# A change to a kernel

A Trainium2 kernel in Tile. Each change is traced through the code before it is run; then its result is given, and at the end why.

## The inputs

From the reference program:

~~~python
D_MODEL = 2048
BATCH = 1
SEQ = 256
DEPTH = 1
W_RWKV = D_MODEL // 4
HEAD_DIM_RWKV = 64
N_HEADS_RWKV = W_RWKV // HEAD_DIM_RWKV
LORA_DECAY = 64
LORA_ICLR = 64
LORA_VRES = 32
LORA_GATE = 128
RWKV_GN_EPS = 64e-5
W_GDN = D_MODEL // 4
HEAD_DIM_GDN = 128
N_HEADS_GDN = W_GDN // HEAD_DIM_GDN
CONV_WIDTH = 4
GDN_CHUNK = 64
W_DIFF = D_MODEL // 2
HEAD_DIM_DIFF = 64
N_HEADS_DIFF = W_DIFF // (2 * HEAD_DIM_DIFF)
Q_BLOCK = 128
RWKV_COLS = 3 * W_RWKV + LORA_DECAY + LORA_ICLR + LORA_GATE
GDN_COLS = 4 * W_GDN + 2 * N_HEADS_GDN
DIFF_COLS = 3 * W_DIFF
N_IN = RWKV_COLS + GDN_COLS + DIFF_COLS
MIX_WIDTH = W_RWKV + W_GDN + W_DIFF
FFN_HIDDEN = -(-8 * D_MODEL // (3 * 256)) * 256
NORM_EPS = 1e-6
kernel_name = "hybrid_rwkv7_gdn_diffattn_block"
_first_inputs = setup_inputs
_narrow_inputs = setup_inputs
~~~

The reference program's inputs, by name, type and shape:

~~~text
x: float32 [1, 256, 2048]
attn_norm_w: float32 [1, 2048]
w_in: float32 [1, 2048, 6920]
w_vres_a: float32 [0, 2048, 32]
mu_rwkv: float32 [1, 1792]
mu_vres: float32 [0, 32]
rwkv_w0: float32 [1, 512]
rwkv_w_lora_b: float32 [1, 64, 512]
rwkv_a0: float32 [1, 512]
rwkv_a_lora_b: float32 [1, 64, 512]
rwkv_g_lora_b: float32 [1, 128, 512]
rwkv_v0: float32 [0, 512]
rwkv_v_lora_b: float32 [0, 32, 512]
rwkv_k_k: float32 [1, 512]
rwkv_k_a: float32 [1, 512]
rwkv_r_k: float32 [1, 8, 64]
rwkv_ln_w: float32 [1, 512]
rwkv_ln_b: float32 [1, 512]
gdn_conv_w: float32 [1, 4, 1536]
gdn_A_log: float32 [1, 4]
gdn_dt_bias: float32 [1, 4]
gdn_norm_w: float32 [1, 128]
diff_q_norm_w: float32 [1, 64]
diff_k_norm_w: float32 [1, 64]
diff_lambda_q1: float32 [1, 64]
diff_lambda_k1: float32 [1, 64]
diff_lambda_q2: float32 [1, 64]
diff_lambda_k2: float32 [1, 64]
diff_subln_w: float32 [1, 128]
w_out: float32 [1, 2048, 2048]
ffn_norm_w: float32 [1, 2048]
w_ffn_in: float32 [1, 2048, 11264]
w_ffn_out: float32 [1, 5632, 2048]
~~~

## The kernel

This version passes the check below. Parts that the changes do not touch are left out, as marked.

~~~python
from contextlib import ExitStack
import numpy as np
import concourse.bass as bass
import concourse.tile as tile
from concourse import mybir
F32 = mybir.dt.float32
F32R = mybir.dt.float32r
AF = mybir.ActivationFunctionType
ALU = mybir.AluOpType
AX = mybir.AxisListType
PSUM = bass.MemoryType.PSUM
P = 128
T = 256
D = 2048
KT = D // P
H_RW, N_RW = 8, 64
H_G = 4
H_D = 8
FFN = 5632
NH = FFN // P
COL_RW = 0
COL_G = 1792
COL_D = 3848
EPS = 1e-6
GN_EPS = 64e-5
CDEC = float(np.exp(-0.5))
OSPLIT = 8
TOKB = 4
NORM_AT = 8
AY = 2
WARM = 5
FIRST = 8
FAR = 8
START = ((0, 1), (1, 1)) + tuple((k, 2) for k in range(2, 16, 2))
SET_NLE = "natural_log_exp_and_others"
SET_SIG = "sigmoid_and_others"
SET_SILU = "silu_and_others"
VCOLS = {}
def _vec_layout():
    off = 0
    for name, n in (
        ("attn_w", 16), ("ffn_w", 16), ("mu", 14), ("w0", 4), ("a0", 4), ("k_k", 4), ("k_a", 4),
        ("r_k", 4), ("ln_w", 4), ("ln_b", 4), ("conv", 48), ("qn", 1), ("kn", 1), ("gn", 1),
        ("sub", 1), ("lq1", 1), ("lk1", 1), ("lq2", 1), ("lk2", 1), ("alog", 4), ("dtb", 4),
    ):
        VCOLS[name] = (off, n)
        off += n
    return off
NV = _vec_layout()
CCOLS = {}
def _constants():
    parts = []
    off = 0
    def add(name, a):
        nonlocal off
        CCOLS[name] = (off, a.shape[1])
        off += a.shape[1]
        parts.append(a.astype(np.float32))
    i = np.arange(P)
    add("ident", np.eye(P))
    add("blk", (i[:, None] // 64 == i[None, :] // 64) * 1.0)
    add("triu", (i[:, None] <= i[None, :]) * 1.0)
    s = i % 64
    t = np.arange(64)
    add("maskA", np.concatenate([(s[:, None] <= t[None, :]) * 1.0, (s[:, None] < t[None, :]) * 1.0], 1))
    add("maskG", np.where(i[:, None] <= i[None, :], 0.0, -30000.0))
    add("maskD", np.concatenate([np.zeros((P, P)), np.where(i[None, :] <= i[:, None], 0.0, -1e30)], 1))
    add("ones", np.ones((P, P)))
    sc = np.ones((P, T))
    sc[:, ::64] = 0.0
    add("scan", sc)
    add("eps", np.tile(np.array([[EPS, GN_EPS, np.log(P ** -0.5)]]), (P, 1)))
    return np.ascontiguousarray(np.concatenate(parts, 1))
CONST = _constants()
EYE32 = np.ascontiguousarray(np.tile(np.eye(32, dtype=np.float32).reshape(1, 32, 32), (64, 1, 1)))
class Acts:
    def __init__(self, tc):
        self.tc, self.nc = tc, tc.nc
        self.cur, self.pre, self.members = None, None, []
    def _dep(self, frm, to):
        self.tc.add_manual_dep(
            frm, to.name,
            mybir.DependencyInfo(mybir.DependencyClass.NoSync, mybir.DependencyReason.DATA),
            reason="table window")
    def window(self, name):
        if name == self.cur:
            return
        ins = self.nc.scalar.preload_act_table_set(name)
        ins = getattr(ins, "ins", ins)
        for m in self.members:
            self._dep(ins, m)
        if self.pre is not None:
            self._dep(ins, self.pre)
        self.cur, self.pre, self.members = name, ins, []
    def __call__(self, out, in_, func, **kw):
        r = self.nc.scalar.activation(out, in_, func, **kw)
        i = getattr(r, "ins", r)
        self._dep(i, self.pre)
        self.members.append(i)
        return r
def trunk(tc, A, out, dbg=None):
    nc = tc.nc
    V, S, G, TE = nc.vector, nc.scalar, nc.gpsimd, nc.tensor
    act = Acts(tc)
    def show(name, ap):
        if dbg is not None:
            dbg(tc, name, ap)
    def pool(name, bufs=1, side="left", space=None):
        kw = {} if space is None else {"space": space}
        if space is None:
            kw["side"] = side
        cm = tc.tile_pool(name=name, bufs=bufs, **kw)
        return cm, cm.__enter__()
    def close(cm):
        cm.__exit__(None, None, None)
    cm_const, pc = pool("const")
    cm_mm, mm_pool = pool("mm", 4, space=PSUM)
    cm_rwp, rw_ps = pool("rwps", 2, space=PSUM)
    cm_gdp, gd_ps = pool("gdps", 2, space=PSUM)
    uid = [0]
    def nm(s):
        uid[0] += 1
        return f"{s}_{uid[0]}"
    def mmbank():
        return mm_pool.tile([P, 512], F32, tag="mm", name=nm("mm"))
    def rwbank():
        return rw_ps.tile([P, 512], F32, tag="rw", name=nm("rw"))
    def gdbank():
        return gd_ps.tile([P, 512], F32, tag="gd", name=nm("gd"))
    tog = [0]
    def anybank():
        tog[0] ^= 1
        return rwbank() if tog[0] else gdbank()
    cst = pc.tile([P, CONST.shape[1]], F32, name="cst")
    vec = pc.tile([P, NV], F32, name="vec")
    def C(name):
        o, n = CCOLS[name]
        return cst[:, o:o + n]
    def vcol(name, j=0, n=1):
        o, _ = VCOLS[name]
        return vec[:, o + j:o + j + n]
    ident = C("ident")
    eps_c = C("eps")[:, 0:1]
    gneps_c = C("eps")[:, 1:2]
    lnsc_c = C("eps")[:, 2:3]
    lora = pc.tile([P, 512], F32, name="lora")
    glora = pc.tile([P, 512], F32, name="glora")
    drv = pc.tile([P, 64], F32, name="drv")
    omu, oka, qw8, sw8, nlam, negA = (drv[:, 0:14], drv[:, 14:18], drv[:, 18:19], drv[:, 19:20],
                                      drv[:, 20:21], drv[:, 21:25])
    lamt = drv[:, 25:29]
    ab = drv[:, 32:48].rearrange("p (c k) -> p c k", k=8)
    ones1 = pc.tile([P, P], F32R, name="ones1")
    rst = pc.tile([P, 12], F32, name="rst")
    rs1, lnr1, rsq64, ss2, rs2 = rst[:, 0:2], rst[:, 2:4], rst[:, 4:6], rst[:, 6:8], rst[:, 8:10]
    ssq = pc.tile([P, 8], F32, name="ssq")
    cm_raw, p_raw = pool("raw", 4)
    cm_hi, p_hi = pool("hi", 4)
    cm_lo, p_lo = pool("lo", 4)
    LA = 3
    units = []
    def unit(w, cols, k0, nk):
        wv = w.rearrange("(k p) c -> p k c", p=P)
        units.append(([wv[:, k0:k0 + nk, c:c + n] for c, n in cols], nk, [n for _, n in cols]))
        return len(units) - 1
    raws, staged = {}, {}
    state = {"fetched": 0, "next": 0}
    def fetch_upto(i):
        while state["fetched"] <= min(i, len(units) - 1):
            u = state["fetched"]
            srcs, nk, ns = units[u]
            n = sum(ns)
            if u < 2 * len(START):
                raw = p_x.tile([P, 1024], F32, tag="raw", name=nm("raw"), bufs=FIRST + 1)
            elif u >= plan["far"]:
                raw = pf.tile([P, 1024], F32, tag="raw", name=nm("raw"), bufs=FAR + 1)
            else:
                raw = p_raw.tile([P, 1024], F32, tag="raw", name=nm("raw"))
            r = raws[u] = raw[:, :nk * n]
            o = 0
            for src, n_ in zip(srcs, ns):
                nc.sync.dma_start(r.rearrange("p (k c) -> p k c", c=n)[:, :, o:o + n_], src)
                o += n_
            state["fetched"] += 1
    def stage_upto(i):
        fetch_upto(min(i + FIRST - LA, 2 * len(START) - 1))
        fetch_upto(i + FAR - LA if i >= plan["far"] else i)
        while state["next"] <= min(i, len(units) - 1):
            u = state["next"]
            srcs, nk, ns = units[u]
            n = sum(ns)
            hi = p_hi.tile([P, 1024], F32R, tag="hi", name=nm("hi"))
            lo = p_lo.tile([P, 1024], F32R, tag="lo", name=nm("lo"))
            r, h, l = raws.pop(u), hi[:, :nk * n], lo[:, :nk * n]
            S.copy(h, r)
            V.tensor_tensor(l, r, h.bitcast(F32), op=ALU.subtract)
            staged[u] = (h.rearrange("p (k c) -> p k c", c=n), l.rearrange("p (k c) -> p k c", c=n))
            state["next"] += 1
    def take(u):
        stage_upto(u + LA)
        return staged.pop(u)
    w_in, w_out, w_fi, w_fo = A["w_in"], A["w_out"], A["w_ffn_in"], A["w_ffn_out"]
    def chunk(w, col, k0=0, k1=KT, koff=0):
        return [(unit(w, [(col, 512)], koff + k, 2), k, 2) for k in range(k0, k1, 2)]
    HALF = (24, 20)
    plan = {"rk": [], "lora": []}
    for k, n in START:
        plan["rk"].append((unit(w_in, [(512, 512)], k, n), k, n))
        plan["lora"].append((unit(w_in, [(1536, 256), (COL_G + 2048, 8)], k, n), k, n))
    for name, col in (("rr", 0), ("rv", 1024)):
        plan[name] = chunk(w_in, col)
    for i, name in ((3, "gz"), (0, "gq"), (1, "gk"), (2, "gv")):
        plan[name] = chunk(w_in, COL_G + 512 * i)
    for g in range(2):
        for j in range(3):
            plan["d", g, j] = chunk(w_in, COL_D + 1024 * j + 512 * g)
    for n in range(4):
        plan["oA", n] = chunk(w_out, 512 * n, 0, OSPLIT)
    for n in range(4):
        plan["oB", n] = chunk(w_out, 512 * n, OSPLIT, KT)
    h0 = 0
    plan["ffn"] = []
    plan["far"] = len(units) + LA + 1
    for nh in HALF:
        ins_ = [(chunk(w_fi, (h0 + c) * P), chunk(w_fi, FFN + (h0 + c) * P)) for c in range(0, nh, 4)]
        outs_ = [chunk(w_fo, 512 * n, 0, nh, h0) for n in range(4)]
        plan["ffn"].append((h0, nh, ins_, outs_))
        h0 += nh
    jobs = []
    def spawn(gen, steps=0):
        jobs.append(gen)
        for _ in range(steps):
            advance(gen)
        return gen
    def advance(gen):
        if gen not in jobs:
            return False
        try:
            next(gen)
            return True
        except StopIteration:
            jobs.remove(gen)
            return False
    def finish(gen):
        while gen in jobs:
            tick()
    def tick():
        for g in list(jobs):
            advance(g)
    def after(first, then):
        first, then = getattr(first, "ins", first), getattr(then, "ins", then)
        act._dep(then, first)
    def products(banks, ul, i, xs, n=512, parts=False):
        u, k0, nk = ul[i]
        wh, wl = take(u)
        if parts:
            seq = [(t, k, p_) for k in range(nk) for p_ in range(3) for t in range(2)]
        else:
            seq = [(t, k, p_) for t in range(2) for k in range(nk) for p_ in (0, 2, 1)]
        seen = [0, 0]
        for t, k, p_ in seq:
            seen[t] += 1
            xh, xl = xs(k0 + k)
            state["mm"] = TE.matmul(banks[t][:, 0:n], lhsT=(xl if p_ == 1 else xh)[:, t * P:(t + 1) * P],
                                    rhs=(wl if p_ == 2 else wh)[:, k, :], start=(i == 0 and seen[t] == 1),
                                    stop=(i == len(ul) - 1 and seen[t] == 3 * nk))
    def proj(ul, xs):
        banks = [mmbank(), mmbank()]
        for i in range(len(ul)):
            products(banks, ul, i, xs)
            tick()
        return banks
    def rsq(out_, in_, scale=1.0, bias=None, b2=None):
        act(out_, in_, AF.Ln, scale=scale, bias=eps_c[:in_.shape[0]] if bias is None else bias)
        if b2 is None:
            act(out_, out_, AF.Exp, scale=-0.5)
        else:
            act(out_, out_, AF.Exp, scale=-0.5, bias=b2)
    cm_hT, p_hT = pool("hT")
    hTh = p_hT.tile([P, KT, T], F32R, name="hTh")
    hTl = p_hT.tile([P, KT, T], F32R, name="hTl")
    xs1 = pc.tile([P, T], F32, name="xs1")
    def hx(k):
        return hTh[:, k, :], hTl[:, k, :]
    cm_x, p_x = pool("xp", side="right")
    x_in = A["x"].rearrange("(t p) d -> t p d", p=P)
    xT_in = A["xT"].rearrange("(k p) t -> p k t", p=P)
    V.memset(xs1, 0.0)
    b = rwbank()
    for _ in range(WARM):
        TE.matmul(b[:, 0:T], lhsT=xs1[:, 0:P], rhs=xs1, start=True, stop=True)
    nc.scalar.dma_start(vec, A["vecs"])
    act.window(SET_NLE)
    def load_x():
        xTs = {}
        def fetch_x(q):
            if q < len(START):
                k0, n = START[q]
                xTs[q] = p_x.tile([P, 2, T], F32, tag="xT", name=nm("xT"), bufs=FIRST // 2 + 1)
                (nc.sync if q else nc.scalar).dma_start(xTs[q][:, 0:n, :], xT_in[:, k0:k0 + n, :])
                fetch_upto(2 * q + 1)
        for q in range(FIRST // 2):
            fetch_x(q)
        for q, (k0, n) in enumerate(START):
            fetch_x(q + FIRST // 2)
            xT = xTs.pop(q)
            xsq = p_x.tile([P, 2, T], F32, tag="xsq", name=nm("xsq"), bufs=2)
            for j in range(n):
                k = k0 + j
                S.activation(hTh[:, k, :], xT[:, j, :], AF.Copy, scale=vcol("attn_w", k))
                V.scalar_tensor_tensor(hTl[:, k, :], xT[:, j, :], vcol("attn_w", k), hTh[:, k, :].bitcast(F32),
                                       op0=ALU.mult, op1=ALU.subtract)
            act(xsq[:, 0:n, :], xT[:, 0:n, :], AF.Square)
            for j in range(n):
                V.tensor_tensor(xs1, xs1, xsq[:, j, :], op=ALU.add)
            if q < 2:
                stage_upto(2 * q + 1)
            if q:
                yield
        nc.sync.dma_start(cst, A["const"])
        yield
        nc.sync.dma_start(lora[0:64, :], A["w_lora_b"])
        nc.sync.dma_start(lora[64:128, :], A["a_lora_b"])
        nc.sync.dma_start(glora, A["g_lora_b"])
    def first_norm():
        b = rwbank()
        for t in range(2):
            after(state["mm"], TE.matmul(b[:, 2 * t:2 * t + 2], lhsT=xs1[:, t * P:(t + 1) * P],
                                         rhs=C("ones")[:, 0:2], start=True, stop=True))
        act(lnr1, b[:, 0:4].rearrange("p (t h) -> p t h", h=2)[:, :, 0], AF.Ln, scale=1.0 / D, bias=eps_c)
        act(rs1, lnr1, AF.Exp, scale=-0.5)
        V.tensor_tensor(rsq64, rs1, rs1, op=ALU.mult)
        V.tensor_scalar(rsq64, rsq64, 1.0 / 64.0, None, op0=ALU.mult)
        V.tensor_scalar(lnr1, lnr1, -0.5, None, op0=ALU.mult)
        yield
        V.tensor_scalar(omu, vcol("mu", 0, 14), -1.0, 1.0, op0=ALU.mult, op1=ALU.add)
        V.tensor_scalar(oka, vcol("k_a", 0, 4), -1.0, 1.0, op0=ALU.mult, op1=ALU.add)
        V.tensor_scalar(qw8, vcol("qn"), 0.125, None, op0=ALU.mult)
        V.tensor_scalar(sw8, vcol("sub"), 0.8, None, op0=ALU.mult)
        V.tensor_copy(ones1, C("ones"))
        V.tensor_tensor(lamt[:, 0:1], vcol("lq1"), vcol("lk1"), op=ALU.mult)
        V.tensor_tensor(lamt[:, 1:2], vcol("lq2"), vcol("lk2"), op=ALU.mult)
        act(negA, vcol("alog", 0, 4), AF.Exp)
        V.tensor_scalar(negA, negA, -1.0, None, op0=ALU.mult)
        b = rwbank()
        after(state["mm"], TE.matmul(b[:, 0:2], lhsT=C("ones"), rhs=lamt[:, 0:2], start=True, stop=True))
        act(lamt[:, 2:4], b[:, 0:2], AF.Exp)
        V.tensor_scalar(nlam, lamt[:, 2:3], -1.0, -0.2, op0=ALU.mult, op1=ALU.add)
        V.tensor_tensor(nlam, nlam, lamt[:, 3:4], op=ALU.add)
        yield from rw_job()
    xl = spawn(load_x(), 1)
    banks_k = [mmbank(), mmbank()]
    banks_lora = [mmbank(), mmbank()]
    for i in range(len(START)):
        tick()
        if i == NORM_AT:
            finish(xl)
            rwj = spawn(first_norm(), 1)
        products(banks_k, plan["rk"], i, hx, parts=True)
        products(banks_lora, plan["lora"], i, hx, 264, parts=True)
    close(cm_x)
    cm_tok, p_tok = pool("tok")
    cm_rq, prq = pool("rwq")
    sgx = prq.tile([P, T], F32, name="sgx")
    bon = prq.tile([P, 4, T], F32, name="bon")
    Yt = prq.tile([P, 2, 512], F32, name="Yt")
    gns = prq.tile([P, 2, 16], F32, name="gns")
    cm_rw, pr = pool("rwp")
    KKR = pr.tile([P, 4, 4, 2, 64], F32, name="KKR")
    AH = pr.tile([P, 4, 2, 4, 128], F32, name="AH")
    KBt = pr.tile([P, 3, 4, 128], F32, name="KBt")
    VU = pr.tile([P, 4, 8, 64], F32, name="VU")
    XT = pr.tile([P, 32, 64], F32, name="XT")
    Pm = pr.tile([P, 32, 32], F32, name="Pm")
# ... lines 375 to 378 left out
    Sbd = pr.tile([P, 4, 128], F32, name="Sbd")
    PC = pr.tile([P, 4, 4], F32, name="PC")
    stmp = pr.tile([P, 4, 64], F32, name="stmp")
    cm_re, pe = pool("rwe", side="right")
    rT = pe.tile([P, 4, T], F32, name="rT")
    kT = pe.tile([P, 4, T], F32, name="kT")
    vT = pe.tile([P, 4, T], F32, name="vT")
    cs = pe.tile([P, 4, T], F32, name="cs")
    Pr = pe.tile([P, 4, 4, 65], F32, name="Pr")
    Pi = pe.tile([P, 4, T], F32, name="Pi")
    aT = pe.tile([P, 4, T], F32, name="aT")
    kk = pe.tile([P, 4, T], F32, name="kk")
    tmp4 = pe.tile([P, 4, T], F32, name="tmp4")
    KB = pe.tile([P, 4, 4, 2, 64], F32, name="KB")
# ... lines 393 to 401 left out
    def tokens(banks, n=512):
        res = []
        for t in range(2):
            tk = p_tok.tile([P, 512], F32, tag="tok", name=nm("tok"), bufs=TOKB)
            S.activation(tk[:, 0:n], banks[t][:, 0:n], AF.Copy, scale=rs1[:, t:t + 1])
            res.append(tk)
        return res
    def turned(toks, i, bank):
        for j in range(2):
            for t in range(2):
                TE.transpose(bank[:, j * T + t * P:j * T + (t + 1) * P],
                             toks[t][:, (2 * i + j) * P:(2 * i + j + 1) * P], ident)
        return bank
    def shift_evac(bank, j, ct, dst):
        src = bank[:, j * T:(j + 1) * T]
        S.activation(dst, src, AF.Copy, scale=omu[:, ct:ct + 1])
        V.scalar_tensor_tensor(dst[:, 1:T], src[:, 0:T - 1], vcol("mu", ct), dst[:, 1:T],
                               op0=ALU.mult, op1=ALU.add)
    def v16(t):
        return t.rearrange("p a (c t) -> p (a c) t", t=64)
# ... lines 422 to 443 left out
    def fill_rw(scr):
        for bl in range(2):
            nc.scalar.dma_start(scr[32 * bl:32 * bl + 32].rearrange("c s t -> s c t"),
                                AHf[64 + 32 * bl:96 + 32 * bl, :, 64 + 32 * bl:96 + 32 * bl])
    def drain_rw(scr2):
        for bl in range(2):
            nc.scalar.dma_start(XT[64 + 32 * bl:96 + 32 * bl, :, 32 * bl:32 * bl + 32],
                                scr2[32 * bl:32 * bl + 32].rearrange("c s t -> s c t"))
# ... lines 452 to 474 left out
        act(Pi, cs, AF.Exp, scale=CDEC)
# ... lines 476 to 494 left out
    def rw_ka():
        for ct in range(4):
            V.tensor_scalar(tmp4[:, ct, :], aT[:, ct, :], vcol("k_a", ct), oka[:, ct:ct + 1],
                            op0=ALU.mult, op1=ALU.add)
        V.tensor_tensor(kT, kT, tmp4, op=ALU.mult)
        yield
        V.tensor_tensor(KBv[:, :, 0, :], v16(kT), v16(Pi), op=ALU.mult)
        V.tensor_tensor(aT, kk, aT, op=ALU.mult)
        yield
        V.tensor_tensor(KKRv[:, :, 1, :], v16(kk), PrV[:, :, 0:64], op=ALU.mult)
        V.scalar_tensor_tensor(KBv[:, :, 1, :], v16(aT), -1.0, v16(Pi), op0=ALU.mult, op1=ALU.mult)
# ... lines 506 to 558 left out
    def rw_recur():
# ... lines 560 to 577 left out
        def hh(par, hp):
            return 2 * hp + par
        def read(c, which, rows):
            b = rwbank()
            for hp in range(4):
                if c > 0:
                    TE.matmul(b[rows, hp * P:(hp + 1) * P], lhsT=KKR[:, hp, c, which, :], rhs=Sbd[:, hp, :],
                              start=(hp == 0), stop=False, skip_group_check=True)
            for h in range(8):
                TE.matmul(b[rows, h * 64:(h + 1) * 64], lhsT=AH[:, c, h % 2, h // 2, 64 * which:64 * which + 64],
                          rhs=VU[:, c, h, :], start=(c == 0 and h == 0), stop=True, skip_group_check=True)
            return b[rows, :]
        up = slice(64, 128)
        for c in range(4):
            yield
            b = read(c, 1, up)
            RH = pr.tile([P, 8, 64], F32, tag="RH", name=nm("RH"), bufs=1)
# ... lines 595 to 621 left out
    def await_(key):
        while key not in ready:
            yield
        return ready.pop(key)
    def rw_job():
        yield from rw_k((yield from await_("rk")))
        yield from rw_lora((yield from await_("lora")))
        yield from rw_ka()
        yield from rw_r((yield from await_("rr")))
        fs = spawn(forward_sub(64, fill_rw, drain_rw, Fa, Fx, Ft, 2))
        yield from rw_v((yield from await_("rv")))
        ready["rw_v"] = True
        while fs in jobs:
            yield
        yield from rw_recur()
# ... lines 637 to 647 left out
    qkv = pg.tile([P, 12, T], F32, name="qkv")
    zs = pg.tile([P, 2, 512], F32, name="zs")
# ... lines 650 to 653 left out
    def conv(toks, ct0):
        for i in range(2):
            yield
            b = turned(toks, i, gdbank())
            for j in range(2):
                ct = ct0 + 2 * i + j
                src = b[:, j * T:(j + 1) * T]
                acc = pg.tile([P, T], F32, tag="cacc", name=nm("cacc"), bufs=2)
# ... lines 662 to 671 left out
    cm_mixrg, p_mixrg = pool("mixrg")
    mixh_a = p_mixrg.tile([P, 8, T], F32R, name="mixh_a")
    mixl_a = p_mixrg.tile([P, 8, T], F32R, name="mixl_a")
    cm_d, pd_ = pool("diff")
    cm_g2, pg2 = pool("gdn2", side="right")
    vtok = pg2.tile([P, 2, 4, 128], F32, name="vtok")
    NT = pg2.tile([P, 2, 4, 128], F32, name="NT")
    AT = pg2.tile([P, 2, 4, 128], F32, name="AT")
    ET = pg2.tile([P, 2, 4, 128], F32, name="ET")
    XG = pg2.tile([P, 8, 128], F32, name="XG")
    XN = pg2.tile([P, 8, 64], F32, name="XN")
    PG = pg2.tile([P, 8, 64], F32, name="PG")
    kdec = pg2.tile([P, 4, 128], F32, name="kdec")
    egc = pg2.tile([P, 4, 128], F32, name="egc")
    sm = pg2.tile([P, 8, 8], F32, name="sm")
    rso = pg2.tile([P, 2, 4], F32, name="rso")
    S1 = ET[:, 0, :, :]
    RG = ET[:, 1, :, :]
# ... lines 690 to 697 left out
    def rw_post():
        for t in range(2):
# ... lines 700 to 704 left out
            sq = p_mixrg.tile([P, 512], F32, tag="sq", name=nm("sq"), bufs=1)
# ... lines 706 to 710 left out
        for i in range(2):
            yield
            b = turned([Yt[:, t, :] for t in range(2)], i, rwbank())
            y2 = p_mixrg.tile([P, 512], F32, tag="y2", name=nm("y2"), bufs=1)
# ... lines 715 to 729 left out
    def gdn_front():
        V.tensor_tensor(ax, ab[:, :, 0:4], vcol("dtb", 0, 4).unsqueeze(1).to_broadcast([P, 2, 4]), op=ALU.add)
        act(ex, ax, AF.Abs)
        act(ex, ex, AF.Exp, scale=-1.0)
        act(ex, ex, AF.Ln, bias=1.0)
        V.scalar_tensor_tensor(sp, ax, 0.0, ex, op0=ALU.max, op1=ALU.add)
        V.tensor_tensor(gg, sp, negA.unsqueeze(1).to_broadcast([P, 2, 4]), op=ALU.mult)
        act(beta, ab[:, :, 4:8], AF.Exp, scale=-1.0)
        V.tensor_scalar(beta, beta, 1.0, None, op0=ALU.add)
        V.reciprocal(beta, beta)
        V.tensor_scalar(nbeta, beta, -1.0, None, op0=ALU.mult)
        def squares(i):
            sq = pg2.tile([P, 512], F32, tag="gsq", name=nm("gsq"), bufs=2)
            sqh = pg2.tile([P, 512], F32R, tag="gsqh", name=nm("gsqh"), bufs=1)
            sql = pg2.tile([P, 512], F32R, tag="gsql", name=nm("gsql"), bufs=1)
            act(sq, qkv[:, 2 * i:2 * i + 2, :].rearrange("p a t -> p (a t)"), AF.Square)
            S.copy(sqh, sq)
            V.tensor_tensor(sql, sq, sqh.bitcast(F32), op=ALU.subtract)
            return sq, sqh, sql
        def l2(i, sqs):
            sq, sqh, sql = sqs
            x2 = qkv[:, 2 * i:2 * i + 2, :].rearrange("p a t -> p (a t)")
            b = gdbank()
            TE.matmul(b, lhsT=ones1, rhs=sqh, start=True, stop=False)
            TE.matmul(b, lhsT=ones1, rhs=sql, start=False, stop=True)
            rsq(sq, b, b2=lnsc_c if i < 2 else None)
            V.tensor_tensor(x2, x2, sq, op=ALU.mult)
# ... lines 757 to 796 left out
        def fill_g(scr):
            for bl in range(4):
                r = slice(32 * bl, 32 * bl + 32)
                nc.scalar.dma_start(scr[8 * bl:8 * bl + 8].rearrange("c s t -> s c t"), NTf[r, :, r])
        def drain_g(scr2):
            for bl in range(4):
                r = slice(32 * bl, 32 * bl + 32)
                nc.scalar.dma_start(XG[r, :, r], scr2[8 * bl:8 * bl + 8].rearrange("c s t -> s c t"))
# ... lines 805 to 827 left out
    def gdn_final():
# ... lines 829 to 866 left out
        for c in range(2):
# ... lines 868 to 895 left out
            sq = pg2.tile([P, 512], F32, tag="gsq", name=nm("gsq"), bufs=2)
# ... lines 897 to 914 left out
    def diff_evac(j, banks, res):
        qns = []
        for t in range(2):
# ... lines 918 to 921 left out
            qn = p_tok.tile([P, 512], F32, tag="tok", name=nm("qn"), bufs=TOKB)
            ss = pd_.tile([P, 8], F32, tag="dss", name=nm("dss"), bufs=2)
# ... lines 924 to 940 left out
    def attention(g, qT, kT_, v_):
        for i in range(2):
            nk = 1 if i == 0 else 2
            W = nk * P
            mask = C("maskD")[:, P:2 * P] if i == 0 else C("maskD")
            s = [pdr.tile([P, 4, T], F32, tag=f"s{m}", name=nm("s"), bufs=1) for m in range(2)]
            st = pdr.tile([P, 2, 4, 4], F32, tag="st", name=nm("st"), bufs=2)
# ... lines 948 to 979 left out
            for k in range(nk):
# ... lines 981 to 983 left out
                pt = pdr.tile([P, 4, P], F32, tag=f"pt{k}", name=nm("pt"), bufs=1)
                S.copy(pt, b.rearrange("p (h t) -> p h t", t=P))
                pts.append(pt)
            yield
            b = anybank()
            for h in range(4):
                for k in range(nk):
                    TE.matmul(b[:, h * P:(h + 1) * P], lhsT=pts[k][:, h, :], rhs=v_[:, k, h * P:(h + 1) * P],
                              start=(k == 0), stop=(k == nk - 1))
            on = pdr.tile([P, 4, P], F32, tag="on", name=nm("on"), bufs=1)
            onf = on.rearrange("p h t -> p (h t)")
            act(onf, b, AF.Square)
            ms = mx[:, :, 1]
            V.tensor_reduce(ms, on, axis=AX.X, op=ALU.add)
            V.tensor_tensor(ms, ms, z[:, :, 2], op=ALU.mult)
            V.tensor_tensor(ms, ms, z[:, :, 2], op=ALU.mult)
            rsq(ms, ms, scale=1.0 / 128.0)
            V.tensor_tensor(ms, ms, z[:, :, 2], op=ALU.mult)
            V.tensor_tensor(on, b.rearrange("p (h t) -> p h t", t=P),
                            ms.unsqueeze(2).to_broadcast([P, 4, P]), op=ALU.mult)
            yield
            yield
            b = anybank()
            for h in range(4):
                TE.transpose(b[:, h * P:(h + 1) * P], on[:, h, :], ident)
            mh = mixh_d[:, 4 * g:4 * g + 4, i * P:(i + 1) * P]
            ml = mixl_d[:, 4 * g:4 * g + 4, i * P:(i + 1) * P]
            bv = b.rearrange("p (h t) -> p h t", t=P)
            S.activation(mh, bv, AF.Copy, scale=sw8)
            V.scalar_tensor_tensor(ml, bv, sw8, mh.bitcast(F32), op0=ALU.mult, op1=ALU.subtract)
    def load_x2():
        for n in range(4):
            for t in range(2):
                nc.sync.dma_start(x2[t][:, 512 * n:512 * (n + 1)], x_in[t][:, 512 * n:512 * (n + 1)])
                yield
    R = {}
    def side_job():
        nonlocal x2, pdr, mixh_d, mixl_d
        rp = spawn(rw_post())
        yield from gdn_front()
        yield from gdn_final()
        while rp in jobs:
            yield
        close(cm_g2)
        close(cm_g)
        R["x2"], p_x2 = pool("x2", side="right")
        x2 = [p_x2.tile([P, D], F32, name=f"xr{t}") for t in range(2)]
        R["dr"], pdr = pool("diffr", side="right")
        mixh_d = pdr.tile([P, 8, T], F32R, name="mixh_d")
        mixl_d = pdr.tile([P, 8, T], F32R, name="mixl_d")
        ready["x2"] = True
        spawn(load_x2())
        for g in range(2):
            ops = yield from await_(("d", g))
            yield from attention(g, *ops)
            ready["att", g] = True
    x2 = pdr = mixh_d = mixl_d = None
    sj = spawn(side_job(), 1)
    for g in range(2):
        ops = []
        for j in range(3):
            banks = proj(plan["d", g, j], hx)
            if j == 2:
                res = pd_.tile([P, 2, 512], F32, tag="dv", name=nm("dv"), bufs=2)
            else:
                res = pd_.tile([P, 4, T], F32, tag=f"dqk{j}", name=nm("dqk"), bufs=2)
            ops.append(res)
            dj = spawn(diff_evac(j, banks, res), 1)
        ready["d", g] = ops
    def mixs(k):
        if k < 8:
            return mixh_a[:, k, :], mixl_a[:, k, :]
        return mixh_d[:, k - 8, :], mixl_d[:, k - 8, :]
    def until(key):
        while key not in ready:
            tick()
    def h2_cols(n):
        for kp in range(2):
            yield
            b = anybank()
            for j in range(2):
                k = 2 * kp + j
# ... lines 1066 to 1068 left out
            for j in range(2):
                k = 4 * n + 2 * kp + j
                src = b[:, j * T:(j + 1) * T]
                S.activation(hTh[:, k, :], src, AF.Copy, scale=vcol("ffn_w", k))
                V.scalar_tensor_tensor(hTl[:, k, :], src, vcol("ffn_w", k), hTh[:, k, :].bitcast(F32),
                                       op0=ALU.mult, op1=ALU.subtract)
    until("x2")
    if OSPLIT > 8:
        until(("att", 0))
    hj = None
    for key in ("oA", "oB"):
        if key == "oB":
            finish(sj)
        for n in range(4):
            banks = proj(plan[key, n], mixs)
            for t in range(2):
                o = x2[t][:, 512 * n:512 * (n + 1)]
                V.tensor_tensor(o, o, banks[t], op=ALU.add)
                if key == "oB":
                    junk = p_tok.tile([P, 512], F32, tag="tok", name=nm("junk"), bufs=TOKB)
                    act(junk, o, AF.Square, accum_out=ssq[:, 4 * t + n:4 * t + n + 1])
            if key == "oB":
                hj = spawn(h2_cols(n))
    V.tensor_reduce(ss2, ssq.rearrange("p (t n) -> p t n", n=4), axis=AX.X, op=ALU.add)
    act(rs2, ss2, AF.Ln, scale=1.0 / D, bias=eps_c)
    act(rs2, rs2, AF.Exp, scale=-0.5)
    show("x1", x2[0])
    show("mixd", mixh_d.bitcast(F32).rearrange("p a t -> p (a t)"))
    show("mixa", mixh_a.bitcast(F32).rearrange("p a t -> p (a t)"))
    close(R["dr"])
    for cm in (cm_d, cm_mixrg, cm_rq, cm_tok):
        close(cm)
    cm_f, pf = pool("ffn")
    act.window(SET_SILU)
    out_v = out.rearrange("(t p) d -> t p d", p=P)
    def hid_cols(sgs, c):
        for i in range(2):
            yield
            b = anybank()
            turned(sgs, i, b)
            h_ = hh_[:, 4 * c + 2 * i:4 * c + 2 * i + 2, :].rearrange("p a t -> p (a t)")
            l_ = hl_[:, 4 * c + 2 * i:4 * c + 2 * i + 2, :].rearrange("p a t -> p (a t)")
            S.copy(h_, b)
            V.tensor_tensor(l_, b, h_.bitcast(F32), op=ALU.subtract)
    for fi, (hh0, nh, ins_, outs_) in enumerate(plan["ffn"]):
        hh_ = pf.tile([P, HALF[0], T], F32R, tag="hidh", name=nm("hidh"))
        hl_ = pf.tile([P, HALF[0], T], F32R, tag="hidl", name=nm("hidl"))
        for c, (ug, uu) in enumerate(ins_):
            bg = proj(ug, hx)
            sgs = []
            for t in range(2):
                sg = pf.tile([P, 512], F32, tag="sg", name=nm("sg"), bufs=4)
                act(sg, bg[t], AF.Silu, scale=rs2[:, t:t + 1])
                sgs.append(sg)
            bu = proj(uu, hx)
            for t in range(2):
                V.tensor_tensor(sgs[t], sgs[t], bu[t], op=ALU.mult)
            spawn(hid_cols(sgs, c))
        for n in range(4):
            banks = proj(outs_[n], lambda k: (hh_[:, k, :], hl_[:, k, :]))
            for t in range(2):
                o = x2[t][:, 512 * n:512 * (n + 1)]
                V.scalar_tensor_tensor(o, banks[t], rs2[:, t:t + 1], o, op0=ALU.mult, op1=ALU.add)
                if fi == len(plan["ffn"]) - 1:
                    nc.scalar.dma_start(out_v[t][:, 512 * n:512 * (n + 1)], o)
    for cm in (cm_f, R["x2"], cm_hT, cm_lo, cm_hi, cm_raw, cm_gdp, cm_rwp, cm_mm, cm_const):
        close(cm)
def _lay(inputs):
    f = {k: np.asarray(v) for k, v in inputs.items()}
    def cols(a):
        return np.ascontiguousarray(a).reshape(-1, P).T
    def pad64(a):
        return np.concatenate([a.reshape(-1), np.zeros(64, a.dtype)]).reshape(P, 1)
    parts = {
# ... lines 1143 to 1148 left out
        "qn": np.tile(f["diff_q_norm_w"][0], 2).reshape(P, 1),
        "kn": np.tile(f["diff_k_norm_w"][0], 2).reshape(P, 1),
# ... lines 1151 to 1153 left out
        "alog": np.tile(f["gdn_A_log"][0].reshape(1, 4), (P, 1)),
        "dtb": np.tile(f["gdn_dt_bias"][0].reshape(1, 4), (P, 1)),
# ... lines 1156 to 1163 left out
def kernel(**inputs):
    import concourse.bacc as _bacc
    from concourse.bass_utils import run_bass_kernel_spmd as _run
    nc = _bacc.Bacc("TRN2", target_bir_lowering=False, num_devices=1)
    arrays, aps = {}, {}
    for name, a in _lay(inputs).items():
        a = np.ascontiguousarray(a)
        arrays[f"in_{name}"] = a
        aps[name] = nc.dram_tensor(f"in_{name}", a.shape, mybir.dt.from_np(a.dtype), kind="ExternalInput").ap()
    out = nc.dram_tensor("out_0", (T, D), F32, kind="ExternalOutput").ap()
# ... lines 1174 to 1178 left out
~~~

## The check

Each version is built for the chip and then run in the instruction-level simulator with its race detector on. The run must end, and the outputs must be finite and agree with the reference within bounds. A version can fail by a data race, a semaphore race, a deadlock, NaN or inf, wrong values, a read of memory that it has not written, or a refusal by the build. The simulator fills memory that was never written with NaN and refuses most reads of bytes that still belong to an earlier tile. Tile gives a tile its slot at its first write; tiles of one tag take their slots in the order in which the code first writes them, while other ready work may be reordered; a deadlock over slots is found when the kernel is built.

## Change 1, to the kernel above

~~~diff
--- before.py
+++ after.py
@@ -29,8 +29,10 @@
 NORM_AT = 8
 AY = 2
 WARM = 5
+AHEAD = 2
 FIRST = 8
-FAR = 8
+PARTS = (12, 8, 8, 8, 8)
+SEVEN = (1, 3, 5)
 START = ((0, 1), (1, 1)) + tuple((k, 2) for k in range(2, 16, 2))
 SET_NLE = "natural_log_exp_and_others"
 SET_SIG = "sigmoid_and_others"
@@ -73,9 +75,26 @@
     return np.ascontiguousarray(np.concatenate(parts, 1))
 CONST = _constants()
 EYE32 = np.ascontiguousarray(np.tile(np.eye(32, dtype=np.float32).reshape(1, 32, 32), (64, 1, 1)))
+class Queue:
+    def __init__(self, tc, eng):
+        self.tc, self.eng, self.on, self.last = tc, eng, False, None
+    def __getattr__(self, name):
+        call = getattr(self.eng, name)
+        def queued(*a, **kw):
+            r = call(*a, **kw)
+            ins = getattr(r, "ins", r)
+            if self.on:
+                if self.last is not None:
+                    self.tc.add_manual_dep(
+                        ins, self.last.name,
+                        mybir.DependencyInfo(mybir.DependencyClass.NoSync, mybir.DependencyReason.DATA),
+                        reason="order of the source")
+                self.last = ins
+            return r
+        return queued
 class Acts:
-    def __init__(self, tc):
-        self.tc, self.nc = tc, tc.nc
+    def __init__(self, tc, eng):
+        self.tc, self.nc, self.eng = tc, tc.nc, eng
         self.cur, self.pre, self.members = None, None, []
     def _dep(self, frm, to):
         self.tc.add_manual_dep(
@@ -93,15 +112,15 @@
             self._dep(ins, self.pre)
         self.cur, self.pre, self.members = name, ins, []
     def __call__(self, out, in_, func, **kw):
-        r = self.nc.scalar.activation(out, in_, func, **kw)
+        r = self.eng.activation(out, in_, func, **kw)
         i = getattr(r, "ins", r)
         self._dep(i, self.pre)
         self.members.append(i)
         return r
 def trunk(tc, A, out, dbg=None):
     nc = tc.nc
-    V, S, G, TE = nc.vector, nc.scalar, nc.gpsimd, nc.tensor
-    act = Acts(tc)
+    V, S, G, TE = Queue(tc, nc.vector), Queue(tc, nc.scalar), nc.gpsimd, Queue(tc, nc.tensor)
+    act = Acts(tc, S)
     def show(name, ap):
         if dbg is not None:
             dbg(tc, name, ap)
@@ -116,7 +135,7 @@
     cm_const, pc = pool("const")
     cm_mm, mm_pool = pool("mm", 4, space=PSUM)
     cm_rwp, rw_ps = pool("rwps", 2, space=PSUM)
-    cm_gdp, gd_ps = pool("gdps", 2, space=PSUM)
+    cm_gdp, gd_ps = pool("gdps", 1, space=PSUM)
     uid = [0]
     def nm(s):
         uid[0] += 1
@@ -125,9 +144,12 @@
         return mm_pool.tile([P, 512], F32, tag="mm", name=nm("mm"))
     def rwbank():
         return rw_ps.tile([P, 512], F32, tag="rw", name=nm("rw"))
-    def gdbank():
-        return gd_ps.tile([P, 512], F32, tag="gd", name=nm("gd"))
-    tog = [0]
+    tog = [0, 0]
+    def gdbank(i=None):
+        if i is None:
+            tog[1] ^= 1
+            i = tog[1]
+        return gd_ps.tile([P, 512], F32, tag=f"gd{i}", name=nm("gd"))
     def anybank():
         tog[0] ^= 1
         return rwbank() if tog[0] else gdbank()
@@ -143,8 +165,6 @@
     eps_c = C("eps")[:, 0:1]
     gneps_c = C("eps")[:, 1:2]
     lnsc_c = C("eps")[:, 2:3]
-    lora = pc.tile([P, 512], F32, name="lora")
-    glora = pc.tile([P, 512], F32, name="glora")
     drv = pc.tile([P, 64], F32, name="drv")
     omu, oka, qw8, sw8, nlam, negA = (drv[:, 0:14], drv[:, 14:18], drv[:, 18:19], drv[:, 19:20],
                                       drv[:, 20:21], drv[:, 21:25])
@@ -172,8 +192,6 @@
             n = sum(ns)
             if u < 2 * len(START):
                 raw = p_x.tile([P, 1024], F32, tag="raw", name=nm("raw"), bufs=FIRST + 1)
-            elif u >= plan["far"]:
-                raw = pf.tile([P, 1024], F32, tag="raw", name=nm("raw"), bufs=FAR + 1)
             else:
                 raw = p_raw.tile([P, 1024], F32, tag="raw", name=nm("raw"))
             r = raws[u] = raw[:, :nk * n]
@@ -184,7 +202,7 @@
             state["fetched"] += 1
     def stage_upto(i):
         fetch_upto(min(i + FIRST - LA, 2 * len(START) - 1))
-        fetch_upto(i + FAR - LA if i >= plan["far"] else i)
+        fetch_upto(i)
         while state["next"] <= min(i, len(units) - 1):
             u = state["next"]
             srcs, nk, ns = units[u]
@@ -202,7 +220,6 @@
     w_in, w_out, w_fi, w_fo = A["w_in"], A["w_out"], A["w_ffn_in"], A["w_ffn_out"]
     def chunk(w, col, k0=0, k1=KT, koff=0):
         return [(unit(w, [(col, 512)], koff + k, 2), k, 2) for k in range(k0, k1, 2)]
-    HALF = (24, 20)
     plan = {"rk": [], "lora": []}
     for k, n in START:
         plan["rk"].append((unit(w_in, [(512, 512)], k, n), k, n))
@@ -218,14 +235,7 @@
         plan["oA", n] = chunk(w_out, 512 * n, 0, OSPLIT)
     for n in range(4):
         plan["oB", n] = chunk(w_out, 512 * n, OSPLIT, KT)
-    h0 = 0
-    plan["ffn"] = []
-    plan["far"] = len(units) + LA + 1
-    for nh in HALF:
-        ins_ = [(chunk(w_fi, (h0 + c) * P), chunk(w_fi, FFN + (h0 + c) * P)) for c in range(0, nh, 4)]
-        outs_ = [chunk(w_fo, 512 * n, 0, nh, h0) for n in range(4)]
-        plan["ffn"].append((h0, nh, ins_, outs_))
-        h0 += nh
+    plan["first"] = chunk(w_fi, 0), chunk(w_fi, FFN)
     jobs = []
     def spawn(gen, steps=0):
         jobs.append(gen)
@@ -279,7 +289,10 @@
     cm_hT, p_hT = pool("hT")
     hTh = p_hT.tile([P, KT, T], F32R, name="hTh")
     hTl = p_hT.tile([P, KT, T], F32R, name="hTl")
-    xs1 = pc.tile([P, T], F32, name="xs1")
+    cm_l, p_l = pool("lora")
+    lora = p_l.tile([P, 512], F32, name="lora")
+    glora = p_l.tile([P, 512], F32, name="glora")
+    xs1 = p_l.tile([P, T], F32, name="xs1")
     def hx(k):
         return hTh[:, k, :], hTl[:, k, :]
     cm_x, p_x = pool("xp", side="right")
@@ -1096,40 +1109,221 @@
     show("mixd", mixh_d.bitcast(F32).rearrange("p a t -> p (a t)"))
     show("mixa", mixh_a.bitcast(F32).rearrange("p a t -> p (a t)"))
     close(R["dr"])
-    for cm in (cm_d, cm_mixrg, cm_rq, cm_tok):
+    for cm in (cm_d, cm_mixrg, cm_rq, cm_tok, cm_l):
         close(cm)
     cm_f, pf = pool("ffn")
     act.window(SET_SILU)
     out_v = out.rearrange("(t p) d -> t p d", p=P)
+    V.on = S.on = TE.on = True
+    NS = len(SEVEN)
+    sums_h = pf.tile([P, NS, 4, P], F32R, name="sums_h")
+    sums_l = pf.tile([P, NS, 4, P], F32R, name="sums_l")
+    dif_h = pf.tile([P, KT // 2 - NS, 2, P], F32R, name="dif_h")
+    dif_l = pf.tile([P, KT // 2 - NS, 2, P], F32R, name="dif_l")
+    wv_i = w_fi.rearrange("(k p) c -> p k c", p=P)
+    wv_o = w_fo.rearrange("(k p) c -> p k c", p=P)
+    queue = []
+    def plan_in(c):
+        ul = []
+        for q in range(KT // 2):
+            srcs = [[wv_i[:, k, c * 512:(c + 1) * 512], wv_i[:, k, FFN + c * 512:FFN + (c + 1) * 512]]
+                    for k in (2 * q, 2 * q + 1)]
+            queue.append(("S" if q in SEVEN else "N", srcs))
+            ul.append((len(queue) - 1, q))
+        return ul
+    def plan_out(n, h0, nh):
+        ul = []
+        for k in range(0, nh, 2):
+            queue.append(("P", [[wv_o[:, h0 + k + j, 512 * n:512 * (n + 1)] for j in range(2)]]))
+            ul.append((len(queue) - 1, k))
+        return ul
+    work = []
+    h0 = 0
+    for pi, nh in enumerate(PARTS):
+        ins_ = [None if h0 + c == 0 else plan_in((h0 + c) // 4) for c in range(0, nh, 4)]
+        work.append((nh, ins_, [plan_out(n, h0, nh) for n in range(4)]))
+        h0 += nh
+    turn = {"raw": 0, "hi": 0, "lo": 0}
+    homes = {"raw": (p_raw, F32, AHEAD), "hi": (p_hi, F32R, 4), "lo": (p_lo, F32R, 4)}
+    def buf(kind):
+        first, dt, more = homes[kind]
+        turn[kind] += 1
+        if turn[kind] % 2:
+            return first.tile([P, 1024], dt, tag=kind, name=nm(kind))
+        return pf.tile([P, 1024], dt, tag=kind, name=nm(kind), bufs=more)
+    loaded, ready_w = {}, {}
+    at = {"load": 0, "stage": 0}
+    def load_upto(i):
+        while at["load"] <= min(i, len(queue) - 1):
+            tiles = []
+            for two in queue[at["load"]][1]:
+                r = buf("raw")
+                for j, src in enumerate(two):
+                    nc.sync.dma_start(r[:, 512 * j:512 * (j + 1)], src)
+                tiles.append(r)
+            loaded[at["load"]] = tiles
+            at["load"] += 1
+    def split(r, n=1024):
+        h, l = buf("hi"), buf("lo")
+        S.copy(h[:, 0:n], r[:, 0:n])
+        return h, l, lambda: V.tensor_tensor(l[:, 0:n], r[:, 0:n], h[:, 0:n].bitcast(F32), op=ALU.subtract)
+    def half(hl, j):
+        return hl[0][:, 512 * j:512 * (j + 1)], hl[1][:, 512 * j:512 * (j + 1)]
+    def stage(i):
+        load_upto(i + 2)
+        while at["stage"] <= min(i, len(queue) - 1):
+            u = at["stage"]
+            kind, r = queue[u][0], loaded.pop(u)
+            if kind != "S":
+                parts_ = [split(t) for t in r]
+                for x in parts_:
+                    x[2]()
+                ready_w[u] = [half(x, j) for x in parts_ for j in range(2)]
+            else:
+                b11, b12 = r[0][:, 0:512], r[0][:, 512:1024]
+                b22 = r[1][:, 512:1024]
+                s1, s0 = split(r[1]), split(r[0], 512)
+                ta = pf.tile([P, 1024], F32, tag="ta", name=nm("ta"), bufs=1)
+                tb = pf.tile([P, 2, 512], F32, tag="tb", name=nm("tb"), bufs=1)
+                V.tensor_tensor(ta[:, 0:512], b22, b12, op=ALU.subtract)
+                V.tensor_tensor(ta[:, 512:1024], ta[:, 0:512], b11, op=ALU.add)
+                s0[2]()
+                s1[2]()
+                sa = split(ta)
+                V.tensor_tensor(tb, r[1].rearrange("p (a c) -> p a c", c=512),
+                                ta[:, 512:1024].unsqueeze(1).to_broadcast([P, 2, 512]), op=ALU.subtract)
+                sb = split(tb.rearrange("p a c -> p (a c)"))
+                sa[2]()
+                sb[2]()
+                ready_w[u] = {"b11": half(s0, 0), "b21": half(s1, 0), "b22": half(s1, 1), "t3": half(sa, 0),
+                              "t2": half(sa, 1), "t4": half(sb, 0), "t1": half(sb, 1)}
+            at["stage"] += 1
+    def triple(bank, a, w, start, stop):
+        for n, (x, y) in enumerate(((a[0], w[0]), (a[0], w[1]), (a[1], w[0]))):
+            TE.matmul(bank, lhsT=x, rhs=y, start=start and n == 0, stop=stop and n == 2)
+    def tok_half(k, t):
+        return hTh[:, k, t * P:(t + 1) * P], hTl[:, k, t * P:(t + 1) * P]
+    def ext_job():
+        for q in range(KT // 2):
+            x = pf.tile([P, 1024], F32, tag="ta", name=nm("xa"), bufs=1)[:, 0:2 * T].rearrange("p (k t) -> p k t", t=T)
+            s_ = pf.tile([P, 2, 512], F32, tag="tb", name=nm("xs"), bufs=1)[:, 0, :].rearrange("p (k t) -> p k t", t=P)
+            V.tensor_tensor(x, hTh[:, 2 * q:2 * q + 2, :].bitcast(F32), hTl[:, 2 * q:2 * q + 2, :].bitcast(F32),
+                            op=ALU.add)
+            if q in SEVEN:
+                i = SEVEN.index(q)
+                a11, a21, a12, a22 = x[:, 0, 0:P], x[:, 0, P:T], x[:, 1, 0:P], x[:, 1, P:T]
+                V.tensor_tensor(s_[:, 0, :], a21, a22, op=ALU.add)
+                V.tensor_tensor(s_[:, 2, :], a11, a21, op=ALU.subtract)
+                V.tensor_tensor(s_[:, 1, :], s_[:, 0, :], a11, op=ALU.subtract)
+                V.tensor_tensor(s_[:, 3, :], a12, s_[:, 1, :], op=ALU.subtract)
+                h_, l_ = sums_h[:, i], sums_l[:, i]
+            else:
+                i = [k for k in range(KT // 2) if k not in SEVEN].index(q)
+                s_ = s_[:, 0:2, :]
+                V.tensor_tensor(s_, x[:, :, 0:P], x[:, :, P:T], op=ALU.subtract)
+                h_, l_ = dif_h[:, i], dif_l[:, i]
+            S.copy(h_, s_)
+            V.tensor_tensor(l_, s_, h_.bitcast(F32), op=ALU.subtract)
+            yield
     def hid_cols(sgs, c):
         for i in range(2):
             yield
-            b = anybank()
+            b = gdbank(1)
             turned(sgs, i, b)
             h_ = hh_[:, 4 * c + 2 * i:4 * c + 2 * i + 2, :].rearrange("p a t -> p (a t)")
             l_ = hl_[:, 4 * c + 2 * i:4 * c + 2 * i + 2, :].rearrange("p a t -> p (a t)")
             S.copy(h_, b)
             V.tensor_tensor(l_, b, h_.bitcast(F32), op=ALU.subtract)
-    for fi, (hh0, nh, ins_, outs_) in enumerate(plan["ffn"]):
-        hh_ = pf.tile([P, HALF[0], T], F32R, tag="hidh", name=nm("hidh"))
-        hl_ = pf.tile([P, HALF[0], T], F32R, tag="hidl", name=nm("hidl"))
-        for c, (ug, uu) in enumerate(ins_):
-            bg = proj(ug, hx)
-            sgs = []
-            for t in range(2):
-                sg = pf.tile([P, 512], F32, tag="sg", name=nm("sg"), bufs=4)
-                act(sg, bg[t], AF.Silu, scale=rs2[:, t:t + 1])
-                sgs.append(sg)
-            bu = proj(uu, hx)
-            for t in range(2):
-                V.tensor_tensor(sgs[t], sgs[t], bu[t], op=ALU.mult)
+    def first_pair(ul):
+        ug, uu = ul
+        bg = proj(ug, hx)
+        sgs = []
+        for t in range(2):
+            sg = pf.tile([P, 512], F32, tag=f"sg{t}", name=nm("sg"), bufs=1)
+            act(sg, bg[t], AF.Silu, scale=rs2[:, t:t + 1])
+            sgs.append(sg)
+        banks = [mmbank(), mmbank()]
+        for i in range(len(uu)):
+            if i == len(uu) - 1:
+                stage(0)
+            products(banks, uu, i, hx)
+            tick()
+        for t in range(2):
+            V.tensor_tensor(sgs[t], sgs[t], banks[t], op=ALU.mult)
+        return sgs
+    def pair(ul):
+        p2, p5, p4, p3 = mmbank(), mmbank(), mmbank(), mmbank()
+        p1, p6 = rwbank(), rwbank()
+        p7 = gdbank(0)
+        s_units = [q for _, q in ul if q in SEVEN]
+        n_units = [q for _, q in ul if q not in SEVEN]
+        for i, (u, q) in enumerate(ul):
+            stage(u + 1)
+            w = ready_w.pop(u)
+            k0, k1 = 2 * q, 2 * q + 1
+            first, last = i == 0, i == len(ul) - 1
+            if q in SEVEN:
+                e = SEVEN.index(q)
+                s1, s2, s3, s4 = [(sums_h[:, e, j, :], sums_l[:, e, j, :]) for j in range(4)]
+                f7, l7 = q == s_units[0], q == s_units[-1]
+                triple(p1, tok_half(k0, 0), w["b11"], f7, l7)
+                triple(p2, tok_half(k1, 0), w["b21"], first, last)
+                triple(p3, s4, w["b22"], first, last)
+                triple(p7, s3, w["t3"], f7, l7)
+                triple(p6, s2, w["t2"], f7, l7)
+                triple(p5, s1, w["t1"], first, last)
+                triple(p4, tok_half(k1, 1), w["t4"], first, last)
+            else:
+                e = [k for k in range(KT // 2) if k not in SEVEN].index(q)
+                for bank, a, col in ((p2, 0, 0), (p5, 1, 1), (p4, 1, 0), (p3, 2, 1)):
+                    for j, k in enumerate((k0, k1)):
+                        x = (dif_h[:, e, j, :], dif_l[:, e, j, :]) if a == 2 else tok_half(k, a)
+                        triple(bank, x, w[2 * j + col], first and j == 0, last and j == 1)
+            tick()
+            if q == s_units[-1]:
+                c11 = pf.tile([P, 512], F32, tag="sg0", name=nm("sg"), bufs=1)
+                u2 = pf.tile([P, 512], F32, tag="u2", name=nm("u2"), bufs=1)
+                u3 = pf.tile([P, 512], F32, tag="sg1", name=nm("sg"), bufs=1)
+                S.copy(c11, p1)
+                V.tensor_tensor(u2, c11, p6, op=ALU.add)
+                V.tensor_tensor(u3, u2, p7, op=ALU.add)
+        c22 = pf.tile([P, 512], F32, tag="c22", name=nm("c22"), bufs=1)
+        V.tensor_tensor(c11, c11, p2, op=ALU.add)
+        V.tensor_tensor(c22, u3, p5, op=ALU.add)
+        V.tensor_tensor(u2, u2, p5, op=ALU.add)
+        V.tensor_tensor(u3, u3, p4, op=ALU.add)
+        V.tensor_tensor(u2, u2, p3, op=ALU.add)
+        act(c11, c11, AF.Silu, scale=rs2[:, 0:1])
+        act(u3, u3, AF.Silu, scale=rs2[:, 1:2])
+        V.tensor_tensor(c11, c11, u2, op=ALU.mult)
+        V.tensor_tensor(u3, u3, c22, op=ALU.mult)
+        return [c11, u3]
+    for pi, (nh, ins_, outs_) in enumerate(work):
+        hh_ = pf.tile([P, PARTS[0], T], F32R, tag="hidh", name=nm("hidh"), bufs=1)
+        hl_ = pf.tile([P, PARTS[0], T], F32R, tag="hidl", name=nm("hidl"), bufs=1)
+        for c, ul in enumerate(ins_):
+            if ul is None:
+                ej = spawn(ext_job())
+                sgs = first_pair(plan["first"])
+                finish(ej)
+            else:
+                sgs = pair(ul)
             spawn(hid_cols(sgs, c))
         for n in range(4):
-            banks = proj(outs_[n], lambda k: (hh_[:, k, :], hl_[:, k, :]))
+            banks = [mmbank(), mmbank()]
+            ul = outs_[n]
+            for i, (u, k0) in enumerate(ul):
+                stage(u + 1)
+                w = ready_w.pop(u)
+                for t in range(2):
+                    for j in range(2):
+                        a = [h[:, k0 + j, t * P:(t + 1) * P] for h in (hh_, hl_)]
+                        triple(banks[t], a, w[j], i == 0 and j == 0, i == len(ul) - 1 and j == 1)
+                tick()
             for t in range(2):
                 o = x2[t][:, 512 * n:512 * (n + 1)]
                 V.scalar_tensor_tensor(o, banks[t], rs2[:, t:t + 1], o, op0=ALU.mult, op1=ALU.add)
-                if fi == len(plan["ffn"]) - 1:
+                if pi == len(work) - 1:
                     nc.scalar.dma_start(out_v[t][:, 512 * n:512 * (n + 1)], o)
     for cm in (cm_f, R["x2"], cm_hT, cm_lo, cm_hi, cm_raw, cm_gdp, cm_rwp, cm_mm, cm_const):
         close(cm)
~~~

### Trace

1. The diff in order.
 - Constants: `AHEAD`, `PARTS`, `SEVEN` arrive; `FAR` goes.
 - `Queue` wraps the vector, scalar and tensor engines and, once `on`, chains each instruction to the previous one. `Acts` calls through it.
 - PSUM pool `gdps`: tag `gd` with 2 buffers becomes tags `gd0` and `gd1` with 1 each; `gdbank(i)` picks or alternates.
 - `lora`, `glora`, `xs1` move from `pc` to a new pool `p_l` above `hT`.
 - The `far` fetch branch, `HALF` and `plan["ffn"]` go; `plan["first"]` holds the first gate and up chunks.
 - `cm_l` is closed before pool `ffn` opens.
 - The FFN is rewritten: `queue` of units, `buf`, `load_upto`, `stage`, `ext_job`, `first_pair`, `pair` (seven products on units 1, 3, 5), and an output loop over five parts.

2. Names and pool order. Printed uses of `FAR`, `HALF`, `plan["far"]` and `plan["ffn"]` all disappear with their definitions. On the left side, `cm_l` opens after `cm_hT`; later come `tok`, `rwq`, `mixrg`, `diff`. The close list `(cm_d, cm_mixrg, cm_rq, cm_tok, cm_l)` is the reverse order. Nothing in the FFN reads `lora`, `glora` or `xs1`.

3. PSUM count: `mm` 4, `rw` 2, `gd0` 1, `gd1` 1, so 8 banks, which is all that the Trainium skill's PSUM page gives. Could alternating single-slot tags lock where two shared slots did not? In the printed lines of `l2`, `attention` and `h2_cols` each bank is read out before another is requested by that job. Bodies of the recurrent gdn code are left out, so nothing is claimed there.

4. SBUF during the FFN, in bytes per partition, padded to 32.
 - `pc`: `cst` 1283 columns 5152, `vec` 138 columns 576, `drv` 256, `ones1` 512, `rst` 64, `ssq` 32: 6592.
 - raw, hi, lo pools: 3 x 16384 = 49152. `hT`: 32768. `x2`: 16384. Subtotal 104896.
 - `ffn`: sums 2 x 6144, dif 2 x 5120, raw 2 x 4096, hi and lo 8 x 4096, `ta` and `tb` 8192, `sg0`, `sg1`, `u2`, `c22` 8192, hid 2 x 12288. That is 12288 + 10240 + 8192 + 32768 + 8192 + 8192 + 24576 = 104448.
 - Total 209344. The SBUF page gives about 208 KiB usable, so about 3,500 bytes remain. It fits.

5. Direction of the chain. `add_manual_dep(ins, self.last.name, ...)` must make `ins` follow `last`. `Acts._dep(i, self.pre)` has the same orientation: an activation follows its table load. So each engine runs in source order. A lock then needs some instruction to wait on one later in source, which turns into a slot count per tag.

6. Raw slots. `stage(i)` calls `load_upto(i + 2)`, so before unit i is staged three units are loaded. Input units use two tiles each, one from `p_raw` (4 slots) and one from `pf` (2 slots). The third `pf` tile has no slot until unit i is staged. Does that lock? Its first write is `nc.sync.dma_start`, not a chained engine. Staging unit i needs only its own raw data, loaded earlier. The DMA simply waits; there is no cycle.

7. Hi and lo slots, written by chained copies and subtracts. An "S" unit makes 4 splits (`s1`, `s0`, `sa`, `sb`), an "N" unit 2, a "P" unit 1. When `stage(u + 1)` is written, only unit u is still unread. Units 1, 3, 5 are never adjacent, so at most 4 + 2 = 6 tiles, 3 in each pool of 4. At the handover, `stage(0)` comes before the last old `products`: one old tile in `p_hi` plus one new. P units number 24 or 16 per part, so parity is even again at the next pair. No lock here.

8. `ta`, `tb` with one slot. `ext_job` uses them eight times, each fully read before the next write in source. The only `stage` call before `finish(ej)` is `stage(0)`, kind "N", which does not touch them. `finish(ej)` precedes the first "S" staging.

9. Does `ext_job` read `hT` columns before they are written? The last `h2_cols` precedes it in `jobs`. Tick 0 yields, tick 1 writes k 12 and 13, tick 2 writes 14 and 15. `ext_job` reads k 12 and 13 at tick 6, 14 and 15 at tick 7. The writes come first.

10. Algebra. `s_` slots: S1 = a21 + a22, S2 = S1 - a11, S3 = a11 - a21, S4 = a12 - S2. `ta` holds T3 = b22 - b12 and T2 = T3 + b11. `tb` holds b21 - T2 (minus T4) and b22 - T2 = b12 - b11 = T1. The sums are c11 = p1 + p2, u2 = p1 + p6, u3 = u2 + p7, c22 = u3 + p5, u2 + p5 + p3 = C12, u3 + p4 = C21 with the sign absorbed. All match Winograd's form.

11. Plain units share p2, p5, p4, p3. p5 gets token 1 times up and reaches both c22 and u2; p3 gets (token 0 minus token 1) times up. Their sum in u2 is token 0 times up. `w[2 * j + col]` selects tile j and half col, as `ready_w` was built. The `dif` index skips SEVEN on both sides.

12. Start flags. p2 to p5 start only at q = 0 (j = 0, first product) and stop at q = 7. p1, p6, p7 start at q = 1 and stop at q = 5. Each is its own bank, so no group clears another's bits under the PSUM page's whole-bank rule. They are read after the stop.

13. Bank reuse. `hid_cols` uses `gd1` only, p7 `gd0`, p1 and p6 the `rw` pair. The pair's own banks are read at q = 5 or at the end of the pair, before the next pair's writes in source. `V.tensor_tensor` always has one PSUM input.

14. `sg0`, `sg1` with one slot. `hid_cols` of the prior chunk yields at tick 0 and transposes at ticks 1 and 2; the next pair writes `c11` and `u3` after tick 5. In the tensor queue the transposes precede it.

15. Hidden columns before use, nh = 8. The last chunk writes columns 4, 5 after output unit 1 and 6, 7 after unit 2; unit 2 reads 4, 5 and unit 3 reads 6, 7. Just in time, in source order. With nh = 12 there are two more units of slack. `hh_` is rebound only after that job ends, and the next part's first write follows all output matmuls. PARTS sums to 44 tiles, 11 chunks of 512, with only the first taken by `first_pair`.

16. Unwritten bytes: `s0` is split over 512 columns and only `half(s0, 0)` is read; hid tiles read only columns below nh. Operand types: every F32R matmul operand is written as F32R by copy or subtract. At the end, `stage(u + 1)` is bounded by `len(queue) - 1`.

17. No fault follows from the printed lines. The riskiest new access is the last hidden pair's read at nh = 8, closed by the tick after unit 2; next is the raw slot shortage, closed by the loads being outside the chains. Residual doubt lies in the left-out users of `gd0` and `gd1` and in the margin of about 3,500 bytes. A pass is expected.

Verdict before the run: it passes the check (chance of passing: 83 in 100).

### Result

The version passed the check.

## Why change 1 passed

A near version read memory that it had not written, or went out of bounds:

~~~text
RuntimeError: Attempt to read data for sbuf tensor hidh_1821_9915 (id: 1575) accessed memory that's potentially conflicting with
  - hidh_1605_8851 (line 1302, 
~~~

From that version to this one:

~~~diff
--- before.py
+++ after.py
@@ -30,7 +30,7 @@
 AY = 2
 WARM = 5
-AHEAD = 3
+AHEAD = 2
 FIRST = 8
-PARTS = (8, 8, 8, 8, 8, 4)
+PARTS = (12, 8, 8, 8, 8)
 SEVEN = (1, 3, 5)
 START = ((0, 1), (1, 1)) + tuple((k, 2) for k in range(2, 16, 2))
@@ -1240,5 +1240,5 @@
         sgs = []
         for t in range(2):
-            sg = pf.tile([P, 512], F32, tag=f"sg{t}", name=nm("sg"), bufs=2)
+            sg = pf.tile([P, 512], F32, tag=f"sg{t}", name=nm("sg"), bufs=1)
             act(sg, bg[t], AF.Silu, scale=rs2[:, t:t + 1])
             sgs.append(sg)
@@ -1282,7 +1282,7 @@
             tick()
             if q == s_units[-1]:
-                c11 = pf.tile([P, 512], F32, tag="sg0", name=nm("sg"), bufs=2)
+                c11 = pf.tile([P, 512], F32, tag="sg0", name=nm("sg"), bufs=1)
                 u2 = pf.tile([P, 512], F32, tag="u2", name=nm("u2"), bufs=1)
-                u3 = pf.tile([P, 512], F32, tag="sg1", name=nm("sg"), bufs=2)
+                u3 = pf.tile([P, 512], F32, tag="sg1", name=nm("sg"), bufs=1)
                 S.copy(c11, p1)
                 V.tensor_tensor(u2, c11, p6, op=ALU.add)
~~~

Each part's hidden tile is filled by jobs that advance only at ticks. The output loop calls `tick()` after each unit's `triple` calls, not before. A spawned `hid_cols` spends its first tick reaching its first `yield`, so the last chunk's first pair of columns is written after output unit 1 and its second pair after unit 2.

`PARTS = (12, 8, 8, 8, 8)` leaves just enough room. At 8 the last chunk holds columns 4 to 7, which units 2 and 3 read. At 12 it holds 8 to 11, read by units 4 and 5.

The near version's list ends in 4. That part has one chunk and two output units: unit 0 reads columns 0 and 1, and unit 1 reads 2 and 3, both before any write of the new `hh_` in the source. With `bufs=1` the bytes still belong to the previous part's tile. The message says this: a read of `hidh_1821_9915` conflicts with `hidh_1605_8851`. That the reader is the last part's output unit 0 is likely; the message names the tile but not the instruction.

The deciding rule comes from the code: generator ticks set the source order of write and read. The message supplies the checker's refusal. What the chip would do is not run.

The trace in hindsight. Step 15 decided it: it counted the ticks and found the columns written "just in time, in source order" at nh = 8, which is the margin that the near version lost at nh = 4. Recounted, the space total of 209344 bytes, the tile counts, the tick order and the Winograd sums all hold. One wording is too strong: step 13 says that `V.tensor_tensor` always has one PSUM input, but the last two multiplies in `pair` have none, and the rule is at most one; nothing rests on it. Step 3 left the gdn bodies that are not printed open, and step 17 carried that doubt along with the margin of about 3,500 bytes; the pass settles both for the build and the simulator.

To carry over. When a change resizes the parts of a loop whose tiles are filled by jobs that advance at ticks, run the smallest part by hand and check that each column's write comes before its read in source order.
